# A change to a kernel

A Trainium2 kernel in Tile. Each change is traced through the code before it is run; then its result is given, and at the end why.

## The inputs

From the reference program:

~~~python
D_MODEL = 1024
BATCH = 1
SEQ = 512
DEPTH = 2
GRID_W = 64
CTX_LEN = 256
N_MIXERS = 2
FF_HIDDEN = 2816
RW_HEAD = 64
RW_HEADS = D_MODEL // RW_HEAD
DECAY_LORA = 64
AAA_LORA = 64
GATE_LORA = 160
HY_N_FILT = 2
HY_BANDS = 16
HY_EMB = 2 * HY_BANDS + 1
HY_HID = 64
HY_FAST_DECAY = 0.3
HY_SLOW_DECAY = 1.5
HY_TARGET = 1e-2
NORM_EPS = 1e-6
GN_EPS = 64e-5
N_RWKV = (DEPTH + N_MIXERS - 1) // N_MIXERS
N_HYENA = DEPTH // N_MIXERS
kernel_name = 'hybrid_rwkv7_hyena_diffusion_block'
F32 = jnp.float32
_first_inputs = setup_inputs
~~~

The reference program's inputs, by name, type and shape:

~~~text
x: float32 [1, 512, 1024]
c: float32 [1, 1024]
ctx: float32 [1, 256, 1024]
c_ctx: float32 [1024]
mod_w: float32 [2, 1024, 9216]
mod_b: float32 [2, 9216]
norm_g: float32 [2, 3, 1024]
ffn_w_gu: float32 [2, 2, 1024, 5632]
ffn_w_down: float32 [2, 2, 2816, 1024]
rw_mix: float32 [1, 6, 1024]
rw_w_rkv: float32 [1, 3, 1024, 1024]
rw_w_o: float32 [1, 1024, 1024]
rw_w0: float32 [1, 2, 1024]
rw_w1: float32 [1, 2, 1024, 64]
rw_w2: float32 [1, 2, 64, 1024]
rw_a0: float32 [1, 2, 1024]
rw_a1: float32 [1, 2, 1024, 64]
rw_a2: float32 [1, 2, 64, 1024]
rw_g1: float32 [1, 1024, 160]
rw_g2: float32 [1, 160, 1024]
rw_k_k: float32 [1, 1024]
rw_k_a: float32 [1, 1024]
rw_r_k: float32 [1, 16, 64]
rw_ln_g: float32 [1, 1024]
rw_ln_b: float32 [1, 1024]
hy_w_in: float32 [1, 1024, 3072]
hy_conv_w: float32 [1, 3, 3072]
hy_conv_b: float32 [1, 3072]
hy_f_w1: float32 [1, 33, 64]
hy_f_b1: float32 [1, 64]
hy_f_freq: float32 [1, 2, 64]
hy_f_w2: float32 [1, 64, 64]
hy_f_b2: float32 [1, 64]
hy_f_w3: float32 [1, 64, 2048]
hy_deltas: float32 [1, 2, 1024]
hy_bias: float32 [1, 2, 1024]
hy_w_out: float32 [1, 1024, 1024]
final_g: float32 [1024]
~~~

## The kernel

This version passes the check below. Parts that the changes do not touch are left out, as marked.

~~~python
import math
from contextlib import ExitStack
import numpy as np
import concourse.bass as bass
import concourse.tile as tile
from concourse import mybir
F32 = mybir.dt.float32
F32R = mybir.dt.float32r
I32 = mybir.dt.int32
AF = mybir.ActivationFunctionType
ALU = mybir.AluOpType
AX = mybir.AxisListType
PSUM = bass.MemoryType.PSUM
DRAM = bass.MemoryType.DRAM
P = 128
D = 1024
DT = D // P
F = 2816
FT = F // P
TL = 512
TC = 256
TA = TL + TC
NP = 4
RING = 10
RKT = 17
LA = 12
LDA = 2
ET = mybir.EngineType
MS = {ET.PE, ET.DVE}
NPREP = 1.0
MXP = 2
KW = 5
PQ = 3
WPOOL = True
PB = 2
BF16 = mybir.dt.bfloat16
NBG = 4
ZB = 12
HFS = 2
HSK = 3
NI = ((5, 5, 7, 0), (4, 4, 4, 5))
PBUF = 2
PSK = 3
NC = TA // 64
LAT = (0, TL, "l")
CTX = (TL, TC, "c")
_PV = (
# ... lines 48 to 57 left out
PVI = {n: i * DT for i, n in enumerate(_PV)}
NPV = len(_PV) * DT
# ... lines 60 to 80 left out
CST = {}
def shape_constants():
    r = np.arange(P)
    parts = {}
    parts["ident"] = np.eye(P)
    parts["bo64"] = (r[:, None] // 64 == r[None] // 64) / 64.0
    sel = np.zeros((P, DT, 16))
    for m in range(DT):
        sel[r, m, 2 * m + r // 64] = 1.0
    parts["sel16"] = sel.reshape(P, P)
    s = r % 64
    t = np.arange(64)
    parts["tri"] = np.stack(
        [s[:, None] < t, s[:, None] <= t, s[:, None] > t, s[:, None] >= t], 1
    ).reshape(P, 2 * P)
    sc = np.ones((P, 6, 65))
    sc[:, :, 0] = 0.0
    parts["scan"] = sc.reshape(P, 390)
    parts["sgn"] = (1.0 - 2.0 * (r % 2)).reshape(P, 1)
    j = 2 * np.arange(16)[None, :, None] + (r // 64)[:, None, None]
    parts["id32"] = (np.arange(32)[None, None, :] == j).reshape(P, 512)
    o = 0
    for n, a in parts.items():
        CST[n] = (o, a.shape[1])
        o += a.shape[1]
    CST["all"] = (0, o)
    cst = np.concatenate([a.astype(np.float32) for a in parts.values()], axis=1)
    selT = np.zeros((48, DT, P), np.float32)
    for m in range(DT):
# ... lines 110 to 113 left out
def hyena_constants():
    L = TL
# ... lines 116 to 129 left out
def host_arrays(I):
    I = {k: np.asarray(v) for k, v in I.items()}
    A = {}
    A["xT"] = I["x"][0].T
    A["ctxT"] = I["ctx"][0].T
    v = pv_vectors(I)
    A["pv"] = np.concatenate([v[n].reshape(DT, P).T for n in _PV], axis=1)
# ... lines 137 to 158 left out
    A = {k: np.ascontiguousarray(a) for k, a in A.items()}
# ... lines 160 to 162 left out
class K:
    def __init__(self, tc, A, ctx):
        self.tc, self.nc, self.A, self.ctx = tc, tc.nc, A, ctx
        self.cp = self.pool("const", 1)
        self.psp = None
        self.rawp = None
        self.splp = None
        self.dram = ctx.enter_context(tc.tile_pool(name="scratch", bufs=1, space=DRAM))
        self.bg = []
        self.uid = 0
    def pool(self, name, bufs, ctx=None):
        return (ctx or self.ctx).enter_context(self.tc.tile_pool(name=name, bufs=bufs))
    def psum(self, cx, bufs=8):
        self.psp = cx.enter_context(self.tc.tile_pool(name="psum", bufs=bufs, space=PSUM))
    def split_pool(self, cx, bufs=3, raw=2):
        self.rawp = self.pool("raw", raw, cx)
        self.nraw = raw
        self.wpool = False
        self.splp = self.pool("spl", bufs, cx)
    def nm(self, s):
        self.uid += 1
        return f"{s}_{self.uid}"
    def ps(self, w=512):
        return self.psp.tile([P, 512], F32, tag="ps", name=self.nm("ps"))[:, :w]
    def const(self, name, shape, dt=F32):
        return self.cp.tile(shape, dt, tag=name, name=name)
    def consts(self):
        nc, A = self.nc, self.A
# ... lines 191 to 202 left out
    def c(self, n):
        o, w = CST[n]
        return self.cst[:, o : o + w]
    def pv(self, n):
        return self.pvt[:, PVI[n] : PVI[n] + DT]
    def mod(self, who, i, k):
        j = (i * 9 + k) if who == "l" else 18 + k
        return self.mods[:, j * DT : (j + 1) * DT]
    def der_slot(self, who, i, s, gate):
        j = (i * 3 + s) * 2 + gate if who == "l" else 12 + s * 2 + gate
        return self.der[:, j * DT : (j + 1) * DT]
    def mod_finish(self, who, i, k):
        nc = self.nc
        s, r = divmod(k, 3)
        if r == 1:
            nc.vector.scalar_tensor_tensor(
                self.der_slot(who, i, s, 0), self.mod(who, i, k), 1.0, self.pv(f"ng{i}{s}"), ALU.add, ALU.mult
            )
        elif r == 2:
            f = 1.0 if s == 1 else 0.5
            nc.vector.tensor_scalar(self.der_slot(who, i, s, 1), self.mod(who, i, k), f, None, ALU.mult)
    def gain(self, who, i, s):
        return self.der_slot(who, i, s, 0)
    def gate(self, who, i, s):
        return self.der_slot(who, i, s, 1)
    def shift(self, who, i, s):
        return self.mod(who, i, 3 * s)
    def mod_place(self, cols, who, i, k):
        self.nc.vector.tensor_add(self.mod(who, i, k), cols, self.pv(f"modb{i}{k}"))
        self.mod_finish(who, i, k)
    def mod_raw(self, i, k, q):
        raw = self.modp.tile([P, D], F32, tag="mraw", name=self.nm("mraw"), bufs=self.nmod)
        self.nc.sync.dma_start(raw, self.A["mod_w"][i, q * P : (q + 1) * P, k * D : (k + 1) * D])
        return raw
    def mod_pe(self, i, k, whos=("l", "c")):
        nc = self.nc
        acc = [self.ps(), self.ps()]
        for q in range(DT):
            raw = self.mod_raw(i, k, q)
            for n in range(2):
                nc.tensor.matmul(
                    acc[n][:2, :], self.cs[:, q, :], raw[:, n * 512 : (n + 1) * 512], start=q == 0, stop=q == DT - 1
                )
        row = self.modp.tile([2, D], F32, tag="mrow", name=self.nm("mrow"))
        for n in range(2):
            nc.scalar.copy(row[:, n * 512 : (n + 1) * 512], acc[n][:2, :])
        pt = self.ps(2 * DT)
        for m in range(DT):
            nc.tensor.transpose(pt[:, 2 * m : 2 * m + 2], row[:, m * P : (m + 1) * P], self.ident[:2, :2])
        for j, who in enumerate(whos):
            self.mod_place(pt[:, j::2], who, i, k)
    def mod_dve(self, i, k, whos):
        nc = self.nc
        accs = [self.modp.tile([P, D], F32, tag=f"macc{w}", name=self.nm("macc")) for w in whos]
        for q in range(DT):
            raw = self.mod_raw(i, k, q)
            for w, acc in zip(whos, accs):
# ... lines 260 to 262 left out
                else:
                    nc.vector.scalar_tensor_tensor(acc, raw, sc, acc, ALU.mult, ALU.add)
            if q % 2 and q < DT - 1:
                yield
        for w, acc in zip(whos, accs):
# ... lines 268 to 274 left out
    def bg_mods(self, lst):
        def gen():
            for i, k, whos in lst:
                yield from self.mod_dve(i, k, whos)
        self.bg.append(gen())
    def bg_step(self, n=1):
        for _ in range(n):
            while self.bg:
                try:
                    next(self.bg[0])
                    break
                except StopIteration:
                    self.bg.pop(0)
    def bg_drain(self):
        while self.bg:
            self.bg_step()
    def plan(self, loads):
        self.wplan = list(loads)
        self.wq = []
        self.wfetch(self.nraw - 1)
    def wfetch(self, n):
        while self.wplan and len(self.wq) < n:
            src, k, cols, rows = self.wplan.pop(0)
            raw = self.rawp.tile([P, 2048], F32, tag="raw", name=self.nm("raw"))[:rows, : k * cols]
            raw = raw.rearrange("p (a c) -> p a c", a=k)
            self.nc.sync.dma_start(raw, src.rearrange("(a p) c -> p a c", p=rows))
            self.wq.append((raw, k, cols, rows))
    def wload(self):
        raw, n, cols, rows = self.wq.pop(0)
        nk = min(n, 1024 // cols)
        his, los = [], []
        for a in range(0, n, nk):
            b = min(nk, n - a)
            hi = self.splp.tile([P, 1024], F32R, tag="whi", name=self.nm("whi"))[:rows, : b * cols]
            lo = self.splp.tile([P, 1024], F32R, tag="wlo", name=self.nm("wlo"))[:rows, : b * cols]
            hi = hi.rearrange("p (a c) -> p a c", a=b)
            lo = lo.rearrange("p (a c) -> p a c", a=b)
            self.split(hi, lo, raw[:, a : a + b, :], a > 0 and self.wpool)
            his += [hi[:, q, :] for q in range(b)]
            los += [lo[:, q, :] for q in range(b)]
        self.wfetch(self.nraw - 1)
        return his, los
    def mm3(self, out, wh, wl, xh, xl, start, stop):
        nc = self.nc
        nc.tensor.matmul(out, wh, xh, start=start, stop=False)
        nc.tensor.matmul(out, wh, xl, start=False, stop=False)
        nc.tensor.matmul(out, wl, xh, start=False, stop=stop)
    def split(self, hi, lo, src, pool=False):
        self.nc.scalar.copy(hi, src)
        (self.nc.gpsimd if pool else self.nc.vector).tensor_tensor(lo, src, hi.bitcast(F32), ALU.subtract)
    def rsqrt(self, pool, v, shape, bufs=None, tags=("rsy", "rst")):
        nc = self.nc
        y = pool.tile(shape, F32, tag=tags[0], name=self.nm("rsy"), bufs=bufs)
        t = pool.tile(shape, F32, tag=tags[1], name=self.nm("rst"), bufs=bufs)
        self.rsqrt_into(y, t, v)
        return y
    def rsqrt_into(self, y, t, v):
        nc = self.nc
        nc.vector.tensor_scalar(y.bitcast(I32), v.bitcast(I32), 1, None, ALU.logical_shift_right)
        nc.vector.tensor_scalar(y.bitcast(I32), y.bitcast(I32), -1, 0x5F3759DF, ALU.mult, ALU.add)
        for _ in range(3):
            nc.vector.tensor_tensor(t, y, y, ALU.mult)
            nc.vector.scalar_tensor_tensor(t, t, -0.5, v, ALU.mult, ALU.mult)
            nc.vector.scalar_tensor_tensor(y, t, 1.5, y, ALU.add, ALU.mult)
    def rms(self, X, o, w):
        nc = self.nc
        acc = self.npool.tile([P, 512], F32, tag="nacc", name=self.nm("nacc"))[:, :w]
        for m in range(DT):
            if m == 0:
                nc.scalar.activation(acc, X[m][:, o : o + w], AF.Square)
            else:
                sq = self.npool.tile([P, 512], F32, tag="nsq", name=self.nm("nsq"))[:, :w]
                nc.scalar.activation(sq, X[m][:, o : o + w], AF.Square)
                nc.vector.tensor_add(acc, acc, sq)
        nt = w // P
        pt = self.ps()
        for j in range(nt):
            nc.tensor.matmul(pt[:, j : j + 1], acc[:, j * P : (j + 1) * P], self.ones, start=True, stop=True)
        v = self.npool.tile([P, 4], F32, tag="nv", name=self.nm("nv"))
        nc.vector.tensor_scalar(v[:, :nt], pt[:, :nt], 1.0 / D, 1e-6, ALU.mult, ALU.add)
        if nt < 4:
            nc.vector.memset(v[:, nt:], 1.0)
        y = self.rsqrt(self.npool, v, [P, 4])
        pb = self.ps(w)
        for j in range(nt):
            nc.tensor.matmul(
                pb[:, j * P : (j + 1) * P], y[:, j : j + 1].to_broadcast([P, P]), self.ident, start=True, stop=True
            )
        return pb
    def norm(self, X, segs, i, s):
        nc = self.nc
        pbs = [self.rms(X, o, w) for o, w, _ in segs]
        W = sum(w for _, w, _ in segs)
        for m in range(DT):
            t = self.npool.tile([P, TA], F32, tag="nt", name=self.nm("nt"))[:, :W]
            for (o, w, who), pb in zip(segs, pbs):
                nc.vector.tensor_mul(t[:, o : o + w], X[m][:, o : o + w], pb)
                nc.scalar.activation(
                    t[:, o : o + w], t[:, o : o + w], AF.Identity,
                    bias=self.shift(who, i, s)[:, m : m + 1], scale=self.gain(who, i, s)[:, m : m + 1],
                )
            yield m, t
    def ffn(self, X, segs, i, s, f, parts, bg_every=1):
        nc, tc = self.nc, self.tc
        W = sum(w for _, w, _ in segs)
        with ExitStack() as cx:
            self.psum(cx)
            self.split_pool(cx)
            hp = self.pool("ffh", 1, cx)
            dp = self.pool("ffd", 1, cx)
            tp = self.pool("fft", 2, cx)
            self.npool = self.pool("ffn", 2, cx)
            self.modp = self.pool("ffm", 1, cx)
            wgu, wd = self.A["wgu"][f], self.A["wd"][f]
            loads = []
            j0 = 0
            for np_ in parts:
                for jp in range(j0, j0 + np_, 2):
                    n2 = min(2, j0 + np_ - jp)
                    loads += [(wgu[:, o + jp * P : o + (jp + n2) * P], DT, n2 * P, P) for o in (0, F)]
                loads += [(wd[j0 * P : (j0 + np_) * P, mp * P : (mp + 2) * P], np_, 2 * P, P) for mp in range(0, DT, 2)]
                j0 += np_
            self.plan(loads)
            hh, hl = [], []
            for m, t in self.norm(X, segs, i, s):
                a = hp.tile([P, W], F32R, tag=f"hh{m}", name=self.nm("hh"))
                b = hp.tile([P, W], F32R, tag=f"hl{m}", name=self.nm("hl"))
                self.split(a, b, t)
                hh.append(a)
                hl.append(b)
            j0 = 0
            nb = max(parts) + 2
            for np_ in parts:
                dh, dl = [], []
                for jp in range(j0, j0 + np_, 2):
                    n2 = min(2, j0 + np_ - jp)
                    wg = self.wload()
                    wu = self.wload()
                    for jj in range(n2):
                        a = dp.tile([P, W], F32R, tag="dh", name=self.nm("dh"), bufs=nb)
                        b = dp.tile([P, W], F32R, tag="dl", name=self.nm("dl"), bufs=nb)
                        for o, w, _ in segs:
# ... lines 417 to 422 left out
                            sg = tp.tile([P, 512], F32, tag="sg", name=self.nm("sg"))[:, :w]
                            nc.scalar.activation(sg, pg, AF.Silu)
                            nc.vector.tensor_mul(sg, sg, pu)
                            self.split(a[:, o : o + w], b[:, o : o + w], sg)
                        dh.append(a)
                        dl.append(b)
                    self.bg_step(bg_every)
                for mp in range(0, DT, 2):
                    wh, wl = self.wload()
                    for mm in range(2):
                        m = mp + mm
                        c = slice(mm * P, (mm + 1) * P)
                        for o, w, who in segs:
                            pt = self.ps(w)
                            for k in range(np_):
                                self.mm3(pt, wh[k][:, c], wl[k][:, c], dh[k][:, o : o + w], dl[k][:, o : o + w],
                                         k == 0, k == np_ - 1)
                            nc.vector.scalar_tensor_tensor(
                                X[m][:, o : o + w], pt, self.gate(who, i, s)[:, m : m + 1], X[m][:, o : o + w],
                                ALU.mult, ALU.add,
                            )
                j0 += np_
            self.bg_drain()
    def scratch(self, name, shape):
        return self.dram.tile(shape, F32, tag=name, name=name)
    def rwkv_scratch(self):
        self.S_k = [self.scratch(f"S_k{m}", [P, TA]) for m in range(DT)]
# ... lines 450 to 460 left out
    def head_rows(self, pool, tag, ri, n, nt, pad):
        nc = self.nc
        out = pool.tile([48, nt * P], F32R, tag=tag, name=self.nm(tag), bufs=1)
        pad = pad[:, : nt * 48].rearrange("p (a c) -> p a c", a=nt)
        nc.gpsimd.memset(pad, 0.0)
        for o in (0, 32):
            nc.scalar.copy(pad[:, :, o : o + n], ri)
        for j0 in range(0, nt, 4):
            k = min(4, nt - j0)
            pt = self.ps(k * P)
            for j in range(k):
                nc.tensor.transpose(pt[:48, j * P : (j + 1) * P], pad[:, j0 + j, :], self.ident)
            c = slice(j0 * P, (j0 + k) * P)
            nc.scalar.copy(out[:, c], pt[:48])
            nc.vector.tensor_sub(out[32:48, c], pt[32:48], out[32:48, c].bitcast(F32))
        return out
    def rwkv_proj(self, X, xclose):
        nc = self.nc
        A = self.A
        for m in range(DT):
            nc.sync.dma_start(self.S_x[m], X[m][:, :TL])
        with ExitStack() as cx:
            self.psq = cx.enter_context(self.tc.tile_pool(name="psq", bufs=PQ, space=PSUM))
            self.psum(cx, 8 - PQ)
            self.split_pool(cx)
            self.wpool = WPOOL
            raw = self.rawp.tile([P, 2048], F32, tag="raw", name=self.nm("raw"))[:48, :D]
# ... lines 488 to 496 left out
            with ExitStack() as c2:
                self.npool = self.pool("rn", 2, c2)
                for m, t in self.norm(X, [LAT, CTX], 0, 1):
                    a = hp.tile([P, TA], F32, tag=f"h{m}", name=self.nm("h"))
# ... lines 501 to 503 left out
            omix = hp.tile([P, 6 * DT], F32, tag="omix", name="omix")
# ... lines 505 to 507 left out
            ep = self.pool("re", 2, cx)
            early = ExitStack()
            xe = self.pool("rxe", 13, early)
            def mix(j, W, pool):
                for m in range(DT):
                    mc = slice(m, m + 1)
                    t = pool.tile([P, TA], F32, tag="xm", name=self.nm("xm"))[:, :W]
# ... lines 515 to 532 left out
            def mixed(j, W):
                xh, xl = [], []
                for m, t in mix(j, W, ep):
                    a = xp.tile([P, TA], F32R, tag="xh", name=self.nm("xh"))[:, :W]
                    b = xp.tile([P, TA], F32R, tag="xl", name=self.nm("xl"))[:, :W]
                    self.split(a, b, t, m % MXP == 1)
                    xh.append(a)
                    xl.append(b)
                return xh, xl
            def prod(ncols, xh, xl, segs):
                for c0 in range(0, ncols, 256):
                    cn = min(256, ncols - c0)
                    wh, wl = self.wload()
                    for c1 in range(0, cn, P):
                        cc = slice(c1, min(c1 + P, cn))
                        mt = cc.stop - cc.start
                        pts = []
                        for o, w, _ in segs:
                            pt = self.ps(w)
                            for k in range(DT):
# ... lines 553 to 555 left out
                        yield (c0 + c1) // P, pts
            both, lat = [LAT, CTX], [LAT]
            def evac(pts, segs, tag, func=AF.Copy, rows=P, scale=1.0):
                t = ep.tile([P, TA], F32, tag="ev", name=self.nm(tag), bufs=3)[:rows]
                for (o, w, _), pt in zip(segs, pts):
                    nc.scalar.activation(t[:, o : o + w], pt, func, scale=scale)
                return t
            def lora(xs, func, stack):
# ... lines 564 to 572 left out
                lo = ep.tile([P, TA], F32, tag="ev", name=self.nm("llo"), bufs=3)
                t2 = ep.tile([P, TA], F32, tag="ev", name=self.nm("ll2"), bufs=3)
# ... lines 575 to 583 left out
            for m, pts in prod(D, xh, xl, both):
# ... lines 585 to 593 left out
                sq = ep.tile([P, TA], F32, tag="ev", name=self.nm("sq"), bufs=3)
# ... lines 595 to 599 left out
            kn = self.midp.tile([P, 3, 96], F32, tag="kn", name="kn")
# ... lines 601 to 606 left out
            pad = ep.tile([P, TA], F32, tag="ev", name=self.nm("pad"), bufs=3)
# ... lines 608 to 610 left out
            def ahead(n):
                done[0] += n
                while done[0] >= 1:
                    next(prep, None)
                    done[0] -= 1
# ... lines 616 to 623 left out
            for m, pts in prod(D, xh, xl, both):
# ... lines 625 to 633 left out
                vt = ep.tile([P, TA], F32, tag="ev", name=self.nm("vt"), bufs=3)
# ... lines 635 to 646 left out
            for m, pts in prod(160, xh, xl, lat):
# ... lines 648 to 650 left out
                a = xp.tile([P, TA], F32R, tag="xh", name=self.nm("gh"))[:rows, :TL]
                b = xp.tile([P, TA], F32R, tag="xl", name=self.nm("gl"))[:rows, :TL]
# ... lines 653 to 667 left out
    def rwkv_prep(self, bp):
        nc = self.nc
        cE = 0.5 * math.exp(-0.5)
        W = TA // 2
# ... lines 672 to 674 left out
        def ps(w):
            return self.psq.tile([P, 512], F32, tag="pq", name=self.nm("pq"))[:, :w]
        def T(tag, w=W, bufs=2):
            return bp.tile([P, W], F32, tag=tag, name=self.nm(tag), bufs=bufs)[:, :w]
        def lora2(m):
            raw = bp.tile([P, 4, P], F32, tag="l2r", name=self.nm("l2r"), bufs=1)
            hi = bp.tile([P, 4, P], F32R, tag="l2h", name=self.nm("l2h"), bufs=1)
            lo = bp.tile([P, 4, P], F32R, tag="l2l", name=self.nm("l2l"), bufs=1)
            nc.sync.dma_start(raw, self.A["wa2"][m])
            nc.scalar.copy(hi, raw)
            nc.gpsimd.tensor_tensor(lo, raw, hi.bitcast(F32), ALU.subtract)
            l2[m] = (hi, lo)
        lora2(0)
        def front(s):
# ... lines 689 to 705 left out
            for d in range(2):
                q = bp.tile([P, nch, 65], F32, tag=f"q{d}", name=self.nm("q"))
# ... lines 708 to 718 left out
                s["a"].append(a)
                if d == 1 and half == 0 and m < DT - 1:
                    lora2(m + 1)
                yield
        def middle(s):
# ... lines 724 to 729 left out
            for d in range(2):
# ... lines 731 to 738 left out
                Ep = bp.tile([P, nch, 65], F32, tag="Ep", name=self.nm("Ep"), bufs=1)
# ... lines 740 to 744 left out
                if d == 0:
                    EA, ER, EK = Em[:, :, 0:64], Em[:, :nl, 1:65], Ep[:, :, 1:65]
                else:
                    EA, ER, EK = Ep[:, :, 1:65], Ep[:, :nl, 0:64], Em[:, :, 0:64]
                AR = bp.tile([P, nch, 2, 64], F32, tag="AR", name=self.nm("AR"), bufs=2)
# ... lines 750 to 755 left out
                KD = bp.tile([P, nch, 2, 64], F32, tag="KD", name=self.nm("KD"), bufs=2)
# ... lines 757 to 770 left out
        def back(s):
            m, wl, o = s["m"], s["wl"], s["o"]
            pt = ps(wl)
            rks = bp.tile([P, P], F32, tag="rks", name=self.nm("rks"), bufs=1)
# ... lines 775 to 796 left out
    def rwkv_scan(self, cx):
# ... lines 798 to 800 left out
        selT = pp.tile([48, NP * P], F32R, tag="selT", name="selTs")
        raw = pp.tile([P, NP, TL], F32, tag="ysum", name=self.nm("raw"))[:48, 0]
# ... lines 803 to 805 left out
        def T(shape, tag, bufs=1):
            return pp.tile(shape, F32, tag=tag, name=self.nm(tag), bufs=bufs)
        def flat(ap):
            n = len(ap.shape)
            if n == 3:
                return ap.rearrange("p a b -> p (a b)")
            return ap.rearrange("p a b c -> p (a b c)")
# ... lines 813 to 821 left out
        def load(i):
# ... lines 823 to 828 left out
            AG = T([P, 2, 2, NP, 2, 64], "AG", RING)
            KK = T([P, 2, NP, 2, 64], "KK", 2)
# ... lines 831 to 840 left out
        def load_v(t, ci):
            v = t.setdefault("v", {})[ci] = T([P, 2, NP, 64], f"SV{t['d']}", 2)
            for hh in range(2):
                nc.sync.dma_start(
                    v[hr[1 - hh], hh].rearrange("p a v -> p (a v)"),
                    self.S_V[t["g"]][t["chs"][ci], hh].rearrange("s a v -> s (a v)"),
                )
        def load_k(t, ci):
            ch = t["chs"][ci]
            k = t.setdefault("k", {})[ci] = T([P, NP, 2, 64], f"KL{t['d']}", 2)
            nc.sync.dma_start(
                k.rearrange("p a s t -> p (a s t)"),
                self.S_K[t["g"], t["d"], ch // 6][ch % 6].rearrange("p a s t -> p (a s t)"),
            )
        def keys(t, ci):
            k = t["k"][ci]
            kt = self.ps()
            for p_ in range(NP):
                nc.tensor.transpose(kt[:, p_ * P : (p_ + 1) * P], k[:, p_].rearrange("p s t -> p (s t)"), self.ident)
            KT = t.setdefault("KT", {})[ci] = T([P, NP, 2, 64], f"KT{t['d']}", 2)
            nc.scalar.copy(flat(KT), kt)
        ev = []
        def evacs(n):
            for _ in range(n):
                if ev:
                    ev.pop(0)()
        def stage_a(t, ci):
# ... lines 868 to 878 left out
            sc = self.psc.tile([P, NP, 2, 2, 64], F32, tag="sc", name=self.nm("sc"))
# ... lines 880 to 901 left out
        def lanes(t):
            Bcc = t["Bc"].rearrange("p c a t -> p (c a) t")
            lin = self.dram.tile([64, 1024], F32, tag=f"lin{t['i'] % 2}", name=self.nm("lin"))
            for hb in range(4):
                nc.sync.dma_start(
                    bass.AP(lin.tensor, lin.offset + hb * 16384, [(32, 32), (1024, 16), (1, 32)]),
                    Bcc[hb * 32 : hb * 32 + 32, :, (hb % 2) * 32 : (hb % 2) * 32 + 32],
                )
            t["lin"] = lin
        def lanes2(t):
            lin = t["lin"]
            L = T([P, 32, 32], "L", 2)
            nc.sync.dma_start(flat(L), bass.AP(lin.tensor, lin.offset, [(0, 2), (1024, 64), (1, 1024)]))
            Dl = T([P, 16, 32], "Dl", 2)
            nc.scalar.copy(flat(Dl), self.c("id32"))
            t["L"] = (L, Dl)
# ... lines 918 to 949 left out
        def halves(d):
            lo, hi = (0, 1) if d == 0 else (1, 0)
            lrs = [slice(hh * 64 + lo * 32, hh * 64 + lo * 32 + 32) for hh in range(2)]
            hrs = [slice(hh * 64 + hi * 32, hh * 64 + hi * 32 + 32) for hh in range(2)]
            return lrs, hrs, slice(lo * 32, lo * 32 + 32), slice(hi * 32, hi * 32 + 32)
        def unlane(t):
            L, Dl = t["L"]
            lrs, hrs, lc, hc = halves(t["d"])
            lout = self.dram.tile([64, 1024], F32, tag=f"lout{t['i'] % 2}", name=self.nm("lout"))
            for pr in range(2):
                nc.sync.dma_start(
                    bass.AP(lout.tensor, lout.offset + pr * 32, [(1024, 64), (64, 16), (1, 32)]), Dl[pr * 64 : pr * 64 + 64]
                )
            t["lout"] = lout
# ... lines 964 to 976 left out
        def off1(t):
# ... lines 978 to 981 left out
            NX = Dlo
# ... lines 983 to 991 left out
        def off2(t):
            lrs, hrs, lc, hc = halves(t["d"])
            XTc = t["XT"].rearrange("p c a t -> p (c a) t")
            NX = t["NX"]
            px = self.ps().rearrange("p (a t) -> p a t", a=16)
            for cp in range(16):
                for hh in range(2):
                    nc.tensor.matmul(px[lrs[hh], cp], NX[hrs[hh], cp], XTc[hrs[hh], cp, hc], start=True, stop=True)
            for hh in range(2):
                nc.scalar.activation(XTc[lrs[hh], :, hc], px[lrs[hh]], AF.Copy, scale=-1.0)
        st = {}
        pss = [self.psp.tile([P, 512], F32, tag=f"pss{d}", name=f"pss{d}", bufs=1) for d in range(2)]
        psy = [self.psp.tile([P, 256], F32, tag=f"psy{d}", name=f"psy{d}", bufs=1) for d in range(2)]
        def carry(t, ci):
            g, d, ch = t["g"], t["d"], t["chs"][ci]
            SV = t["v"][ci]
            if t["b"] == 0 and ci == 0:
                st["S", d] = None
                for hh in range(2):
# ... lines 1011 to 1018 left out
        def rhs(t, ci):
# ... lines 1020 to 1024 left out
            R = t["R"] = T([P, NP, 64], f"RHS{t['d']}", 1)
# ... lines 1026 to 1031 left out
        def solve(t, ci):
            SV, R = t["v"][ci], t["R"]
            up = pss[t["d"]][:, :256].rearrange("p (a v) -> p a v", a=NP)
            for p_ in range(NP):
                for hh in range(2):
                    nc.tensor.matmul(up[hr[hh], p_], t["XT"][hr[hh], ci, p_], R[hr[hh], p_], start=True, stop=True)
            for hh in range(2):
                nc.scalar.activation(SV[hr[hh], hh], up[hr[hh]], AF.Copy, scale=-1.0)
        def advance(t, ci):
# ... lines 1041 to 1053 left out
            if ch < 8:
                yp = t["yp"]
                for p_ in range(NP):
                    for hh in range(2):
                        h_ = hr[hh]
                        nc.tensor.matmul(yp[h_, p_], UV[h_, hh, p_], Hu[h_, p_], start=False, stop=p_ == NP - 1)
                if t["b"] == 1 and d == 0 and ci == 0:
                    st["y"] = T([P, NP, TL], "ysum", 1)
                ys = st["y"][:, :, ch * 64 : ch * 64 + 64]
# ... lines 1063 to 1066 left out
        def skew(gens, every=1):
            live = []
            gens = list(gens)
            n = 0
            while gens or live:
                if gens and n % every == 0:
                    live.append(gens.pop(0))
                n += 1
                live = [x for x in live if next(x, 0) is None]
                yield
        def post(g, ysum):
            W = TL // 2
# ... lines 1079 to 1127 left out
        def step(gen, n):
            for _ in range(n):
                if next(gen, 0) == 0:
                    return
        def drain(gen):
            for _ in gen:
                pass
        N = len(blocks)
# ... lines 1136 to 1139 left out
        def scores():
            x = next(nxt, None)
            if x is not None:
                count[0] += 1
                while count[1] < 2 * N and 2 * count[1] < count[0] + LDA:
                    load(count[1])
                    count[1] += 1
                stage_a(*x)
        inv = [none]
        def inverse(t):
            lanes(t)
            lanes2(t)
            t["inv"] = invert(t)
        def istep(n):
            step(inv[0], n)
        def uninverse(t):
            drain(t["inv"])
            unlane(t)
            unlane2(t)
# ... lines 1159 to 1185 left out
        M = len(lines[0])
        at = lambda d, n: lines[d][n] if 0 <= n < M else None
        for k in range(M + 3):
# ... lines 1189 to 1204 left out
            if b:
                carry(*b)
            if pb and pb[0]["b"] == 2 and pb[1] == 3:
                bg = post(pb[0]["g"], st["y"])
            step(bg, NBG)
# ... lines 1210 to 1228 left out
            if a:
                if a[0]["b"] == 1 and a[1] == 0:
                    drain(bg)
                advance(*a)
# ... lines 1233 to 1251 left out
    def out_proj(self, X, i, w, load):
        nc = self.nc
        with ExitStack() as cx:
            self.psum(cx)
            self.split_pool(cx)
            yp = self.pool("oy", 1, cx)
            tp = self.pool("ot", 2, cx)
            self.plan([(w[:, mp * P : (mp + 2) * P], DT, 2 * P, P) for mp in range(0, DT, 2)])
            yh, yl = [], []
            for m in range(DT):
                if load:
                    nc.sync.dma_start(X[m], self.S_x[m])
                t = tp.tile([P, TL], F32, tag="yt", name=self.nm("yt"))
                nc.sync.dma_start(t, self.S_y[m])
                a = yp.tile([P, TL], F32R, tag=f"yh{m}", name=self.nm("yh"))
                b = yp.tile([P, TL], F32R, tag=f"yl{m}", name=self.nm("yl"))
# ... lines 1268 to 1279 left out
    def rwkv(self, X, xclose, newX):
        nc = self.nc
        with ExitStack() as cx:
            self.rwkv_scratch()
            mp = self.midp = self.pool("mid", 1, cx)
            self.rk32 = mp.tile([P, DT], F32, tag="rk32", name="rk32")
            nc.vector.tensor_scalar(self.rk32, self.pv("r_k"), 32.0, None, ALU.mult)
            self.omka = mp.tile([P, DT], F32, tag="omka", name="omka")
            nc.vector.tensor_scalar(self.omka, self.pv("k_a"), -0.5, 1.0, ALU.mult, ALU.add)
            self.hka = mp.tile([P, DT], F32, tag="hka", name="hka")
            nc.vector.tensor_scalar(self.hka, self.pv("k_a"), 0.5, None, ALU.mult)
            self.hkk = mp.tile([P, DT], F32, tag="hkk", name="hkk")
            nc.vector.tensor_scalar(self.hkk, self.pv("k_k"), 0.5, None, ALU.mult)
            self.hw0 = mp.tile([P, 2, DT], F32, tag="hw0", name="hw0")
            self.ha0 = mp.tile([P, 2, DT], F32, tag="ha0", name="ha0")
            for d in range(2):
                nc.vector.tensor_scalar(self.hw0[:, d], self.pv(f"w0{d}"), 0.5, None, ALU.mult)
                nc.vector.tensor_scalar(self.ha0[:, d], self.pv(f"a0{d}"), 0.5, None, ALU.mult)
            self.PC = mp.tile([P, DT, 2, NC], F32, tag="PC", name="PC")
            with ExitStack() as c2:
                mp = self.midp = self.pool("mid2", 1, c2)
                self.midw, self.mida = (
                    [mp.tile([P, TA], F32R, tag=f"{n}{d}", name=f"{n}{d}") for d in range(2)] for n in ("mw", "ma")
                )
                self.selT = mp.tile([48, D], F32R, tag="selT", name="selT")
                self.rwkv_proj(X, xclose)
            with ExitStack() as c2:
                self.psc = c2.enter_context(self.tc.tile_pool(name="pscore", bufs=1, space=PSUM))
                self.psum(c2, 2)
                with self.tc.manual_schedule(engines=MS):
                    self.rwkv_scan(c2)
        X = newX()
        self.out_proj(X, 0, self.A["wo"], True)
        return X
    def hyena_filters(self, fd, sp, mkwp, ps):
        nc = self.nc
        A = self.A
        TWO_PI = 2 * math.pi
# ... lines 1318 to 1320 left out
        MAGIC = 1.5 * 2**23
        LIM = float(np.nextafter(np.float32(math.pi), np.float32(0)))
        def load(n, shape):
            t = sp.tile(shape, F32, tag=n, name=n)
            nc.sync.dma_start(t, A[n])
            return t
        zT, fw1, fw2, fsm = load("zT", [33, TL]), load("fw1", [33, 64]), load("fw2", [64, 64]), load("fsm", [64, 4])
        fw3, negt = load("fw3", [64, 2 * D]), load("negt", [P, 4])
        delt = sp.tile([P, 2 * D], F32, tag="delt", name="delt")
        nc.sync.dma_start(delt, A["delt"].to_broadcast([P, 2 * D]))
        nc.scalar.activation(delt, delt, AF.Abs)
        def sine(pt, j, tag):
            a = sp.tile([64, TL], F32, tag=tag, name=tag)
            k = sp.tile([64, TL], F32, tag="sink", name=self.nm("sink"))
            nc.vector.tensor_scalar(a, pt[:64], fsm[:, 2 * j : 2 * j + 1], fsm[:, 2 * j + 1 : 2 * j + 2], ALU.add, ALU.mult)
            nc.vector.tensor_scalar(k, a, 1.0 / TWO_PI, None, ALU.mult)
            nc.vector.tensor_scalar(k, k, MAGIC, None, ALU.add)
            nc.vector.tensor_scalar(k, k, -MAGIC, None, ALU.add)
            for cc in (c1, c2, c3):
                nc.vector.scalar_tensor_tensor(a, k, -cc, a, ALU.mult, ALU.add)
            nc.vector.tensor_scalar(a, a, LIM, -LIM, ALU.min, ALU.max)
            nc.scalar.activation(a, a, AF.Sin)
            return a
# ... lines 1344 to 1352 left out
        for n in range(2):
            for hf in range(2):
                co = n * D + hf * 512
                fh, fl = [], []
                for tt in range(4):
                    pt = ps()
                    nc.tensor.matmul(pt, h2[:, tt * P : (tt + 1) * P], fw3[:, co : co + 512], start=True, stop=True)
                    e = wp.tile([P, 512], F32, tag="e", name=self.nm("e"), bufs=2)
                    nc.scalar.activation(e, delt[:, co : co + 512], AF.Exp, scale=negt[:, tt : tt + 1])
                    nc.vector.tensor_mul(e, e, pt)
                    a = wp.tile([P, 512], F32R, tag=f"fh{tt}", name=self.nm("fh"))
                    b = wp.tile([P, 512], F32R, tag=f"fl{tt}", name=self.nm("fl"))
# ... lines 1365 to 1369 left out
                for q in range(2):
                    G = wp.tile([P, 6, 512], F32, tag="G", name=self.nm("G"))
                    for bl in range(2):
                        for im in range(2):
# ... lines 1374 to 1381 left out
                            else:
                                nc.vector.scalar_tensor_tensor(
                                    dst, G[:, 2 * im, :] if not (q == 0 and im) else g0i, self.c("sgn"), pt, ALU.mult, ALU.add
                                )
                            if q == 0 and im and bl == 0:
                                g0i = wp.tile([P, 512], F32, tag="g0i", name=self.nm("g0i"))
# ... lines 1388 to 1393 left out
                    S = self.S_G[n][hf][q]
# ... lines 1395 to 1399 left out
    def load_split(self, pool, name, src, n, cols):
        nc = self.nc
        raw = self.rawp.tile([P, 2048], F32, tag="raw", name=self.nm("raw"))[:, : n * cols].rearrange("p (a c) -> p a c", a=n)
        nc.sync.dma_start(raw, src.rearrange("(a p) c -> p a c", p=P))
        hi = pool.tile([P, n, cols], F32R, tag=name + "h", name=name + "h")
        lo = pool.tile([P, n, cols], F32R, tag=name + "l", name=name + "l")
        self.split(hi, lo, raw)
        return hi, lo
    def hyena(self, X, xclose, newX):
        nc = self.nc
        A = self.A
# ... lines 1411 to 1418 left out
        with ExitStack() as cx:
            self.split_pool(cx, 2)
            cols = lambda w, o: [(w[:, o + c0 : o + c0 + 256], DT, 256, P) for c0 in range(0, D, 256)]
            cp = self.pool("yc", 1, cx)
# ... lines 1423 to 1426 left out
            def pair(pool):
                return [pool.tile([P, 4, 512], F32R, tag="vt" + "hl"[j], name=self.nm("vt")) for j in range(2)]
            def token_major(m, u, vt):
                pt = self.ps()
                for tt in range(4):
                    nc.tensor.transpose(pt[:, tt * P : (tt + 1) * P], u[:, tt * P : (tt + 1) * P], self.ident)
                c = slice((m % 4) * P, (m % 4 + 1) * P)
                pv = pt.rearrange("p (a c) -> p a c", a=4)
                nc.scalar.copy(vt[0][:, :, c], pv)
                nc.vector.tensor_sub(vt[1][:, :, c], pv, vt[0][:, :, c].bitcast(F32))
            vts = {}
            with ExitStack() as c1:
                psq = c1.enter_context(self.tc.tile_pool(name="psf", bufs=4, space=PSUM))
                self.psum(c1, 4)
                hp = self.pool("yh", 1, c1)
                up = self.pool("yu", 3, c1)
                sp = self.pool("hfs", 1, c1)
                filt = self.hyena_filters(
                    fd, sp, lambda: self.pool("hfw", 1, c1), lambda: psq.tile([P, 512], F32, tag="pf", name=self.nm("pf"))
# ... lines 1446 to 1448 left out
                with ExitStack() as c2:
                    self.npool = self.pool("yn", 2, c2)
                    for m, t in self.norm(X, [LAT], 1, 1):
                        a = hp.tile([P, TL], F32R, tag=f"hh{m}", name=self.nm("hh"))
                        b = hp.tile([P, TL], F32R, tag=f"hl{m}", name=self.nm("hl"))
# ... lines 1454 to 1457 left out
                def conv3(q, m, pt):
                    u = up.tile([P, TL], F32, tag="u", name=self.nm("u"))
                    cw = [self.pv(f"cw{j}{q}")[:, m : m + 1] for j in range(3)]
                    nc.scalar.activation(u, pt, AF.Identity, bias=self.pv(f"cb{q}")[:, m : m + 1], scale=cw[1])
                    nc.vector.scalar_tensor_tensor(u[:, 1:], pt[:, : TL - 1], cw[0], u[:, 1:], ALU.mult, ALU.add)
                    nc.vector.scalar_tensor_tensor(u[:, : TL - 1], pt[:, 1:], cw[2], u[:, : TL - 1], ALU.mult, ALU.add)
                    nc.sync.dma_start(S_u[q * DT + m], u)
                    return u
# ... lines 1466 to 1484 left out
                for _ in filt:
                    pass
            self.psum(cx)
            v2 = self.pool("yw", 1, cx)
            zp = self.pool("yz", ZB, cx)
            gp = self.pool("yg", 1, cx)
            tp = self.pool("yt", 2, cx)
            X = newX()
            for m in range(DT):
                nc.sync.dma_start(X[m], self.S_x[m])
            def spectra(n, hf, vt, Z):
                for q in range(2):
                    G = gp.tile([P, 6 - 2 * q, 512], F32, tag=f"G{q}", name=self.nm("G"))
                    nc.sync.dma_start(G, self.S_G[n][hf][q])
                    V = {}
# ... lines 1500 to 1516 left out
                    for (bl, im), ts in terms.items():
                        acc = tp.tile([P, 512], F32, tag="za", name=self.nm("za"))
                        for j, (vk, gk, sg) in enumerate(ts):
                            if j == 0:
                                nc.vector.tensor_mul(acc, V[vk], G[:, gk, :])
                            else:
                                t = tp.tile([P, 512], F32, tag="zt", name=self.nm("zt"))
                                nc.vector.tensor_mul(t, V[vk], G[:, gk, :])
                                nc.gpsimd.tensor_tensor(acc, acc, t, ALU.add if sg > 0 else ALU.subtract)
                        a = zp.tile([P, 512], F32R, tag="zh", name=self.nm("zh"))
                        b = zp.tile([P, 512], F32R, tag="zl", name=self.nm("zl"))
# ... lines 1528 to 1530 left out
            def inverse(n, hf, Z, mm):
# ... lines 1532 to 1539 left out
                z = tp.tile([P, TL], F32, tag="gv", name=self.nm("gv"))
                nc.sync.dma_start(z, S_u[2 * DT + m] if n == 0 else S_z[m])
                x = tp.tile([P, TL], F32, tag="gx", name=self.nm("gx"))
# ... lines 1543 to 1546 left out
            def conv(n, hf):
                Z = {}
# ... lines 1549 to 1565 left out
            live, step = [], 0
            while gens or live:
                if gens and step % HSK == 0:
                    live.append(gens.pop(0))
                step += 1
# ... lines 1571 to 1582 left out
    def final(self, X, out):
        nc = self.nc
        with ExitStack() as cx:
            self.psum(cx)
            self.npool = self.pool("fn", 2, cx)
            pb = self.rms(X, 0, TL)
            for m in range(DT):
                t = self.npool.tile([P, TL], F32, tag="ft", name=self.nm("ft"))
                nc.vector.scalar_tensor_tensor(t, X[m], self.pv("fg")[:, m : m + 1], pb, ALU.mult, ALU.mult)
                nc.sync.dma_start(out[m * P : (m + 1) * P], t)
def build(tc, A, out):
    with ExitStack() as ctx:
        nc = tc.nc
        k = K(tc, A, ctx)
        k.consts()
        xs = ExitStack()
        xp = xs.enter_context(tc.tile_pool(name="x0", bufs=1, side="right"))
        X = [xp.tile([P, TA], F32, tag=f"x{m}", name=f"x0{m}") for m in range(DT)]
        k.nmod = 8
        with ExitStack() as cx:
            k.psum(cx)
            k.modp = k.pool("m0", 1, cx)
            k.mod_pe(0, 0)
            for m in range(DT):
                nc.sync.dma_start(X[m][:, :TL], A["xT"][m * P : (m + 1) * P])
                nc.sync.dma_start(X[m][:, TL:], A["ctxT"][m * P : (m + 1) * P])
            k.mod_pe(0, 1)
        k.nmod = 2
        both = ("l", "c")
        lat = ("l",)
        k.bg_mods([(0, 2, both), (0, 3, both), (0, 4, both), (0, 5, lat), (0, 6, lat), (0, 7, lat), (0, 8, lat)])
        k.ffn(X, [LAT, CTX], 0, 0, 0, [4, 4, 4, 4, 4, 2], 3)
        def new_x(tag):
            st = ExitStack()
            p = st.enter_context(tc.tile_pool(name=tag, bufs=1, side="right"))
            return st, lambda: [p.tile([P, TL], F32, tag=f"x{m}", name=f"{tag}{m}") for m in range(DT)]
        box = {}
        def open_x(tag):
            st, mk = new_x(tag)
            box["st"] = st
            return mk()
        X = k.rwkv(X, xs.close, lambda: open_x("x1"))
        k.bg_mods([(1, j, lat) for j in range(5)])
        k.ffn(X, [LAT], 0, 2, 1, [8, 8, 6], 2)
        k.bg_mods([(1, j, lat) for j in range(5, 9)])
        k.ffn(X, [LAT], 1, 0, 2, [8, 8, 6], 2)
        X = k.hyena(X, box["st"].close, lambda: open_x("x2"))
        k.ffn(X, [LAT], 1, 2, 3, [8, 8, 6], 1)
        k.final(X, out)
        box["st"].close()
_OUT = (D, TL)
def kernel(**inputs):
    import concourse.bacc as _bacc
    from concourse.bass_utils import run_bass_kernel_spmd as _run
    arrays = host_arrays(inputs)
    nc = _bacc.Bacc("TRN2", target_bir_lowering=False, num_devices=1)
    args = {n: nc.dram_tensor(f"in_{n}", a.shape, F32, kind="ExternalInput").ap() for n, a in arrays.items()}
    out = nc.dram_tensor("out_0", _OUT, F32, kind="ExternalOutput").ap()
    with tile.TileContext(nc, schedule_with_timeline_sim=True) as tc:
        build(tc, args, out)
    r = _run(nc, [{f"in_{n}": a for n, a in arrays.items()}], core_ids=[0])
    return np.ascontiguousarray(r.results[0]["out_0"].T)[None]
~~~

## The check

Each version is built for the chip and then run in the instruction-level simulator with its race detector on. The run must end, and the outputs must be finite and agree with the reference within bounds. A version can fail by a data race, a semaphore race, a deadlock, NaN or inf, wrong values, a read of memory that it has not written, or a refusal by the build. The simulator fills memory that was never written with NaN and refuses most reads of bytes that still belong to an earlier tile. Tile gives a tile its slot at its first write; tiles of one tag take their slots in the order in which the code first writes them, while other ready work may be reordered; a deadlock over slots is found when the kernel is built. The race detector takes semaphore waits and drains, with what follows from them, as order. Queue order serves between TensorE's matmuls and transposes, except in the row-tile case below; on another engine it does not order a compute instruction's write after an earlier compute instruction's read, whatever the distance. It also counts as data races, when nothing orders them, two engines on one PSUM bank and 32-partition quadrant, reads included; two matmuls from different row tiles of one tiling mode into one bank and quadrant; and two Pool instructions in which different Q7 cores both read or both write the same 16 partitions, the cores being counted from each operand's start partition. A wait on an engine's compute instruction covers its earlier compute instructions. Most reads of SBUF or PSUM bytes last written under another tensor's name are refused, padding included.

## Change 1, to the kernel above

~~~diff
--- before.py
+++ after.py
@@ -174,10 +174,12 @@
         return (ctx or self.ctx).enter_context(self.tc.tile_pool(name=name, bufs=bufs))
     def psum(self, cx, bufs=8):
         self.psp = cx.enter_context(self.tc.tile_pool(name="psum", bufs=bufs, space=PSUM))
-    def split_pool(self, cx, bufs=3, raw=2):
+    def raw_pool(self, cx, raw=2):
         self.rawp = self.pool("raw", raw, cx)
         self.nraw = raw
         self.wpool = False
+    def split_pool(self, cx, bufs=3, raw=2):
+        self.raw_pool(cx, raw)
         self.splp = self.pool("spl", bufs, cx)
     def nm(self, s):
         self.uid += 1
@@ -361,9 +363,9 @@
                 pb[:, j * P : (j + 1) * P], y[:, j : j + 1].to_broadcast([P, P]), self.ident, start=True, stop=True
             )
         return pb
-    def norm(self, X, segs, i, s):
-        nc = self.nc
-        pbs = [self.rms(X, o, w) for o, w, _ in segs]
+    def norm(self, X, segs, i, s, pbs=None):
+        nc = self.nc
+        pbs = pbs or [self.rms(X, o, w) for o, w, _ in segs]
         W = sum(w for _, w, _ in segs)
         for m in range(DT):
             t = self.npool.tile([P, TA], F32, tag="nt", name=self.nm("nt"))[:, :W]
@@ -374,16 +376,18 @@
                     bias=self.shift(who, i, s)[:, m : m + 1], scale=self.gain(who, i, s)[:, m : m + 1],
                 )
             yield m, t
-    def ffn(self, X, segs, i, s, f, parts, bg_every=1):
+    def ffn(self, X, segs, i, s, f, parts, first=None):
         nc, tc = self.nc, self.tc
         W = sum(w for _, w, _ in segs)
         with ExitStack() as cx:
             self.psum(cx)
-            self.split_pool(cx)
+            self.raw_pool(cx)
             hp = self.pool("ffh", 1, cx)
+            self.npool = self.pool("ffn", 2, cx)
+            pbs = first() if first else None
+            self.splp = self.pool("spl", 3, cx)
             dp = self.pool("ffd", 1, cx)
             tp = self.pool("fft", 2, cx)
-            self.npool = self.pool("ffn", 2, cx)
             self.modp = self.pool("ffm", 1, cx)
             wgu, wd = self.A["wgu"][f], self.A["wd"][f]
             loads = []
@@ -396,7 +400,7 @@
                 j0 += np_
             self.plan(loads)
             hh, hl = [], []
-            for m, t in self.norm(X, segs, i, s):
+            for m, t in self.norm(X, segs, i, s, pbs):
                 a = hp.tile([P, W], F32R, tag=f"hh{m}", name=self.nm("hh"))
                 b = hp.tile([P, W], F32R, tag=f"hl{m}", name=self.nm("hl"))
                 self.split(a, b, t)
@@ -426,7 +430,7 @@
                             self.split(a[:, o : o + w], b[:, o : o + w], sg)
                         dh.append(a)
                         dl.append(b)
-                    self.bg_step(bg_every)
+                    self.bg_step()
                 for mp in range(0, DT, 2):
                     wh, wl = self.wload()
                     for mm in range(2):
@@ -441,6 +445,7 @@
                                 X[m][:, o : o + w], pt, self.gate(who, i, s)[:, m : m + 1], X[m][:, o : o + w],
                                 ALU.mult, ALU.add,
                             )
+                    self.bg_step()
                 j0 += np_
             self.bg_drain()
     def scratch(self, name, shape):
@@ -1599,19 +1604,21 @@
         xp = xs.enter_context(tc.tile_pool(name="x0", bufs=1, side="right"))
         X = [xp.tile([P, TA], F32, tag=f"x{m}", name=f"x0{m}") for m in range(DT)]
         k.nmod = 8
-        with ExitStack() as cx:
-            k.psum(cx)
-            k.modp = k.pool("m0", 1, cx)
-            k.mod_pe(0, 0)
-            for m in range(DT):
-                nc.sync.dma_start(X[m][:, :TL], A["xT"][m * P : (m + 1) * P])
-                nc.sync.dma_start(X[m][:, TL:], A["ctxT"][m * P : (m + 1) * P])
-            k.mod_pe(0, 1)
-        k.nmod = 2
         both = ("l", "c")
         lat = ("l",)
+        def first():
+            with ExitStack() as cx:
+                k.modp = k.pool("m0", 1, cx)
+                k.mod_pe(0, 1)
+                for m in range(DT):
+                    nc.sync.dma_start(X[m][:, :TL], A["xT"][m * P : (m + 1) * P])
+                    nc.sync.dma_start(X[m][:, TL:], A["ctxT"][m * P : (m + 1) * P])
+                pbs = [k.rms(X, o, w) for o, w, _ in (LAT, CTX)]
+                k.mod_pe(0, 0)
+            k.nmod = 2
+            return pbs
         k.bg_mods([(0, 2, both), (0, 3, both), (0, 4, both), (0, 5, lat), (0, 6, lat), (0, 7, lat), (0, 8, lat)])
-        k.ffn(X, [LAT, CTX], 0, 0, 0, [4, 4, 4, 4, 4, 2], 3)
+        k.ffn(X, [LAT, CTX], 0, 0, 0, [4, 4, 4, 4, 4, 2], first)
         def new_x(tag):
             st = ExitStack()
             p = st.enter_context(tc.tile_pool(name=tag, bufs=1, side="right"))
@@ -1623,11 +1630,11 @@
             return mk()
         X = k.rwkv(X, xs.close, lambda: open_x("x1"))
         k.bg_mods([(1, j, lat) for j in range(5)])
-        k.ffn(X, [LAT], 0, 2, 1, [8, 8, 6], 2)
+        k.ffn(X, [LAT], 0, 2, 1, [8, 8, 6])
         k.bg_mods([(1, j, lat) for j in range(5, 9)])
-        k.ffn(X, [LAT], 1, 0, 2, [8, 8, 6], 2)
+        k.ffn(X, [LAT], 1, 0, 2, [8, 8, 6])
         X = k.hyena(X, box["st"].close, lambda: open_x("x2"))
-        k.ffn(X, [LAT], 1, 2, 3, [8, 8, 6], 1)
+        k.ffn(X, [LAT], 1, 2, 3, [8, 8, 6])
         k.final(X, out)
         box["st"].close()
 _OUT = (D, TL)
~~~

### Trace

1. The diff, hunk by hunk.
   - `split_pool` is divided: `raw_pool` opens pool "raw" and sets `nraw` and `wpool`, and `split_pool` then opens "spl".
   - `norm` takes an optional list `pbs` in place of its own `rms` calls.
   - `ffn` swaps `bg_every` for `first`. It opens raw, ffh and ffn, calls `first()`, then opens spl, ffd, fft and ffm.
   - `norm` is called with `pbs`.
   - `self.bg_step(bg_every)` after each `jp` trip becomes `self.bg_step()`, and one `bg_step()` is added after each `mp` trip.
   - `build` moves `mod_pe(0, 0)`, `mod_pe(0, 1)` and the X loads into `first()`. That function uses a nested pool "m0", and `rms` runs between the two mods.
   - The `ffn` calls lose their step counts 3, 2, 2, 1.

2. Pools. Does `rms` have an npool, and does the background work have a modp? `self.npool = self.pool("ffn", 2, cx)` stands before `first()`. Inside it `k.modp` is m0, which closes with its ExitStack; `self.modp = self.pool("ffm", 1, cx)` follows before any `bg_step`. The generator given to `bg_mods` runs no body until its first `next`, so `mod_raw` sees ffm and `nmod` = 2. Nesting is last-in first-out: m0 opens after raw, ffh and ffn and closes before spl opens. `out_proj` and the later `ffn` calls have valid pools too. Closed.

3. Space while m0 is open. raw is 2 x 8 = 16 KiB, ffh 16 x 3 = 48, ffn about 15, m0 8 x 4 + 4 = 36, and x0 8 x 3 = 24 on the right. That is about 139 KiB plus constants. After m0 closes the set is the earlier one: raw 16, ffh 48, ffn 15, spl 24, ffd 2 x 6 x 3 = 36, fft 4, ffm and x0, in another order. No growth there.

4. PSUM slots. One tag "ps" has 8 slots. First writes run as follows: `mod_pe(0,1)` takes 3 (acc, acc, pt); `rms` LAT takes 2 (pt, pb); `rms` CTX takes 2; `mod_pe(0,0)` takes 3. That is 10 tiles. Tiles 9 and 10 need slots of finished tiles: tiles 1 to 3 end with the copies to `row` and with `mod_place`, neither of which needs a later slot. The two pb tiles stay live until `norm` has read them for m = 7. `norm` with `pbs` takes no PSUM tile, so the later pg and pu tiles wait only for readers that can run. No cycle.

5. Values of the split norm. `rms` reads X, which is loaded before it in program order. `norm` needs `shift(who, 0, 0)` (k = 0) and `gain` (k = 1). Both `mod_pe` calls precede `norm` in program order, so Tile sees writers before readers. `pbs or [...]` keeps a non-empty list in the order LAT, CTX, matching `segs`. For the other three calls `pbs` is None and `rms` runs as before. Closed.

6. Background steps. Which of their results does the same `ffn` read? The first `ffn` has i = 0, s = 0. Its down projection reads `self.gate(who, i, s)[:, m : m + 1]`, which is `der_slot(who, 0, 0, 1)`: column group 1 for "l", and 12 + 0 + 1 = 13 for "c". `mod_finish` writes that group only for r == 2, so for k = 2. The printed producer of k = 2 is the first background entry, `(0, 2, both)`. `mod_pe` covers k = 0 and k = 1 only; they write group 0 and, for "c", group 12.

7. Steps that entry needs. In `mod_dve`, `if q % 2 and q < DT - 1: yield` gives yields at q = 1, 3 and 5. The accumulation over q = 6 and 7 and the final loop come after the third yield. The final loop is partly left out (268 to 274), but it comes after the `q` loop, so placement cannot come earlier than the fourth `next`.

8. Count in the earlier version. `parts[0]` = 4, so `range(0, 4, 2)` gives jp = 0 and 2. Two trips of `bg_step(3)` make 6 steps before `mp` = 0, at least the 4 that the `q` loop requires. The gate could thus be placed before its first reader.

9. Count in the changed version. jp = 0: one step, stopping at q = 1. jp = 2: one step, stopping at q = 3. Then `mp` = 0 starts with two steps done. For m = 0, segment "l", `scalar_tensor_tensor` reads column 0 of der group 1; for "c" it reads column 0 of group 13. m = 1 reads column 1 of both. Only after that does the new `self.bg_step()` run the third step, stopping at q = 5. `mp` = 2 therefore reads m = 2 and m = 3 also before placement, and the fourth step, which can reach the final loop, follows it. From `mp` = 4 on the gate can have been written.

10. Can scheduling save it? The reader is traced before the writer, so Tile records a write after that read, not a read after the write. The gate write must wait for the reads of m = 0 to 3. Reordering of ready work cannot move the write ahead of them.

11. What is in those bytes? `self.der` is a constant tile, with its slot given by an earlier write such as `gain`; groups 1 and 13 have no printed write before these reads. The body of `consts` is left out, so a fill of `der` there cannot be excluded from the page, but no printed line shows one. On the printed lines the read takes bytes never written, which the simulator holds as NaN.

12. The other `ffn` calls. The second reads gate (0, 2), k = 8, and its norm reads k = 6 and 7. All are finished by `self.bg_drain()` at the end of the first. The third reads k = 0, 1, 2 of i = 1, drained at the end of the second. The fourth reads k = 6, 7, 8, drained in the third. Only the first consumes a result of its own background work.

13. A remaining place: the added `bg_step()` in the `mp` loop touches ffm tiles, mods and der through Tile-tracked instructions, so it adds order but no untracked access.

14. Weighing. The pool reordering, the held PSUM tiles and the moved mods close. The fault is the gate for k = 2: two background steps precede its first read, at least four are needed, and this holds on every schedule. The first event is the read of the unwritten gate columns at `mp` = 0, m = 0, so the forecast is a read of never-written memory; an unseen fill in `consts` would turn it into wrong values instead.

Verdict before the run: it reads memory that it has not written, or goes out of bounds (chance of passing: 3 in 100).

### Result

The version read memory that it had not written, or went out of bounds.

~~~text
RuntimeError: Attempt to read data for sbuf tensor der_67 (id: 10) accessed memory that's uninitialized
~~~

## Trying a fix

Steps 6 to 9 found this. `der_67` in the message is the tile `der`, whose gate columns for k = 2 are read at `mp` = 0 after two background steps, with at least four needed. The lowered `bg_step` count caused it; the repair tried here restores enough early steps.

~~~diff
--- before.py
+++ after.py
@@ -431,5 +431,5 @@
                         dh.append(a)
                         dl.append(b)
-                    self.bg_step()
+                    self.bg_step(3 if first and j0 == 0 else 1)
                 for mp in range(0, DT, 2):
                     wh, wl = self.wload()
~~~

The first part of the first `ffn` again makes 2 x 3 = 6 steps before `mp` = 0, the count of the passing kernel, so both gate groups are written before their first read. Later trips keep the change's single steps. No tile or pool is added. The remaining risk is a fault in the new pool order or the held PSUM tiles that this read hid. Chance of passing: 88 in 100.

The patched version passed the check.

The pass confirms that six early steps place the gate before its first read; the patched version was not run on a chip. The patch cures the order, and gives up the change's single step per `jp` trip in the first part of the first `ffn`. Four steps is the printed lower bound. The other three `ffn` calls need no mending.

## Why change 1 failed

Tile takes dependencies from the order in which the code issues instructions, so a reader gets no dependency on a writer that a generator issues later. In the passing kernel `bg_step(3)` per `jp` trip issued the k = 2 writer before the down projection's first read.

By the code, a chip would be harmed too (not run): the down projection's result would be scaled by whatever those bytes held before it is added to the residual.

The trace in hindsight. Steps 8 and 9 decided it, and they hold. The sums, 10 PSUM tiles and about 139 KiB among them, recount the same. Steps 7 and 11 rested on left-out lines, the tail of `mod_dve` and `consts`, and said so. The result settles the doubt in step 11: `der` had no fill covering the bytes read.

To carry over. When a change re-spaces calls to a generator that issues work in the background, count its yields up to the write and the calls made before the first reader in the code; Tile adds no dependency on a writer issued later.
